# A change to a kernel

A Trainium2 kernel in raw Bass. Each change is traced through the code before it is run; then its result is given, and at the end why.

## The inputs

From the reference program:

~~~python
D_MODEL = 1024
BATCH = 1
SEQ = 512
DEPTH = 2
N_MIXERS = 2
N_Q_HEADS = 16
N_KV_HEADS = 2
HEAD_DIM = 64
QKV_DIM = (N_Q_HEADS + 2 * N_KV_HEADS) * HEAD_DIM
WINDOW = 128
ATTN_BLOCK = 128
N_REL_BUCKETS = 32
REL_MAX_DISTANCE = 128
CONV_DIM = D_MODEL
CONV_WIDTH = 3
N_GROUPS = 4
EXPERTS_PER_GROUP = 8
N_EXPERTS = N_GROUPS * EXPERTS_PER_GROUP
TOP_K_IN_GROUP = 2
EXPERT_FF = 512
MOE_BLOCK = 128
RMS_EPS = 1e-5
N_ATTN_LAYERS = (DEPTH + 1) // 2
N_CONV_LAYERS = DEPTH // 2
kernel_name = "hybrid_swa_shortconv_hmoe"
_drawn_inputs = setup_inputs
def setup_inputs(seed: int = 0) -> dict:
    key = jax.random.key(seed)
    ks = jax.random.split(key, 24)
    f32 = jnp.float32
    nrm = lambda k, shape, s: (jax.random.normal(k, shape, f32) * s)
    D = D_MODEL
    return {
        "x": nrm(ks[0], (BATCH, SEQ, D), 1.0),
        "norm_mix": 1.0 + nrm(ks[1], (DEPTH, D), 0.02),
        "norm_ffn": 1.0 + nrm(ks[2], (DEPTH, D), 0.02),
        "final_norm": 1.0 + nrm(ks[3], (D,), 0.02),
        "rel_bias": nrm(ks[4], (N_REL_BUCKETS, N_Q_HEADS), 0.5),
        "attn_w_qkv": nrm(ks[5], (N_ATTN_LAYERS, D, QKV_DIM), D ** -0.5),
        "attn_b_qkv": nrm(ks[6], (N_ATTN_LAYERS, QKV_DIM), 0.02),
        "attn_w_o": nrm(ks[7], (N_ATTN_LAYERS, N_Q_HEADS * HEAD_DIM, D), (N_Q_HEADS * HEAD_DIM) ** -0.5),
        "attn_b_o": nrm(ks[8], (N_ATTN_LAYERS, D), 0.02),
        "attn_sinks": nrm(ks[9], (N_ATTN_LAYERS, N_Q_HEADS), 1.0),
        "conv_w_in": nrm(ks[10], (N_CONV_LAYERS, D, 3 * CONV_DIM), D ** -0.5),
        "conv_w": nrm(ks[11], (N_CONV_LAYERS, CONV_WIDTH, CONV_DIM), CONV_WIDTH ** -0.5),
        "conv_w_out": nrm(ks[12], (N_CONV_LAYERS, CONV_DIM, D), CONV_DIM ** -0.5),
        "moe_w_group": nrm(ks[13], (DEPTH, D, N_GROUPS), D ** -0.5),
        "moe_b_group": nrm(ks[14], (DEPTH, N_GROUPS), 0.01),
        "moe_w_expert": nrm(ks[15], (DEPTH, D, N_EXPERTS), D ** -0.5),
        "moe_b_expert": nrm(ks[16], (DEPTH, N_EXPERTS), 0.01),
        "moe_w_gate_up": nrm(ks[17], (DEPTH, N_EXPERTS, D, 2 * EXPERT_FF), D ** -0.5),
        "moe_w_down": nrm(ks[18], (DEPTH, N_EXPERTS, EXPERT_FF, D), EXPERT_FF ** -0.5),
    }
def setup_inputs(seed=0):
    import zlib
    import numpy as np
    out = dict(_drawn_inputs(seed))
    spreads = {}
    factors = {}
    for name, (base, spread) in spreads.items():
        noise = np.random.default_rng([zlib.crc32(name.encode()), seed]).standard_normal(out[name].shape)
        drawn = base * np.exp(spread * noise) if base else spread * noise
        out[name] = __import__('jax').numpy.asarray(drawn.astype(out[name].dtype))
    for name, factor in factors.items():
        out[name] = (out[name] * factor).astype(out[name].dtype)
    return out
~~~

## The kernel

This version passes the check below. Parts that the changes do not touch are left out, as marked.

~~~python
from contextlib import ExitStack
import concourse.bass as bass
from concourse import mybir
P = 128
F32R = mybir.dt.float32r
F32 = mybir.dt.float32
I32 = mybir.dt.int32
U32 = mybir.dt.uint32
ALU = mybir.AluOpType
ACT = mybir.ActivationFunctionType
X = mybir.AxisListType.X
BLOCK = 64
BIG_SLOTS = 2
SMALL_SLOTS = 2
RMS_EPS = 1e-5
MASKED = -1e30
PAD = -3e38
WINDOW = 128
BUCKETS = 32
ARENA = 13328
MAX_DIST = 128
def bucket_bounds():
    import math
    import numpy as np
    exact = BUCKETS // 2
    d = np.arange(WINDOW)
    far = exact + (np.log(np.maximum(d, exact).astype(np.float32) / exact) / math.log(MAX_DIST / exact)
                   * (BUCKETS - exact)).astype(np.int32)
    b = np.where(d < exact, d, np.minimum(far, BUCKETS - 1))
    return [(k, int(d[b == k].min()), int(d[b == k].max())) for k in range(BUCKETS) if (b == k).any()]
def build_trunk(nc, x, norm_mix, norm_ffn, final_norm, rel_bias, w_qkv, b_qkv, w_o, b_o, sinks,
                w_in, conv_w, w_out, w_group, b_group, w_expert, b_expert, w_gate_up, w_down, out):
    _, T, D = x.shape
    TT, DT = T // P, D // P
    L, E = w_gate_up.shape[0], w_gate_up.shape[1]
    FF = w_down.shape[2]
    FT = FF // P
    NG = w_group.shape[2]
    EG = E // NG
    H = sinks.shape[1]
    HD = 64
    KV = (w_qkv.shape[2] - H * HD) // (2 * HD)
    HG = H // KV
    GP = 8
    NR = GP + E
    ROUNDS = T // BLOCK
    HALF = D // 2
    PAIRS = E // 2
    LAST_CUTS = 4
    NONE = 2 * T
    with ExitStack() as ctx:
        def sb(name, shape, dt=F32):
            return ctx.enter_context(nc.sbuf_tensor(name, shape, dt))
        def sem(name):
            return ctx.enter_context(nc.semaphore(name))
# ... lines 56 to 61 left out
        with ExitStack() as first:
            plain = {k: first.enter_context(nc.sbuf_tensor(k, shape, F32)) for k, shape in shared.items()}
        rounded = {k: sb(k + "_parts", shape, F32R) for k, shape in shared.items()}
        big, small, xr, xt, arena = (plain[k] for k in shared)
        h = sb("h", [P, TT, D])
        gain = sb("gain", [P, D])
        ident = sb("ident", [P, P])
        upper = sb("upper", [P, P])
        ones = sb("ones", [P, P])
# ... lines 71 to 84 left out
        ps = [ctx.enter_context(nc.psum_tensor(f"ps{i}", [P, 512], F32)) for i in range(8)]
        toeplitz = nc.dram_tensor("toeplitz", [H, 3 * P], F32, kind="Internal").ap()
        rows_dram = [nc.dram_tensor(f"rows{l}", [2 * NONE, HALF], F32, kind="Internal").ap() for l in range(L)]
        class Carve:
            def __init__(self, at=0):
                self.at = at
            def __call__(self, *shape):
                n = 1
                for s in shape:
                    n *= s
                a = arena[:, self.at:self.at + n]
                self.at += n
                assert self.at <= ARENA, self.at
                if len(shape) == 1:
                    return a
                names = "abcd"[:len(shape)]
                return a.rearrange(f"p ({' '.join(names)}) -> p {' '.join(names)}",
                                   **{k: s for k, s in zip(names[1:], shape[1:])})
# ... lines 103 to 124 left out
        def backwards(a):
            *lead, (step, n) = [list(x) for x in a.ap]
            return bass.AP(tensor=a.tensor, offset=a.offset + (n - 1) * step, ap=[*lead, [-step, n]])
        def parts(a):
            return bass.AP(tensor=rounded[a.tensor.name], offset=a.offset, ap=[list(x) for x in a.ap])
# ... lines 130 to 141 left out
        rt = cut(TT, 256)
        xg = cut(DT, 2 * BLOCK)
        silu = cut(2, FF)
# ... lines 145 to 147 left out
        x_high = cut(TT, D)
        y_rows = cut(2, HALF)
        dcol = cut(TT, 2)
        where_f = cut(2)
        where = cut(2).bitcast(I32)
        picked = rt.rearrange("p t c -> p (t c)")
        hid = gain[:].rearrange("p (j f) -> p j f", j=2)
        early = xt[:].rearrange("p (a k b) c -> p a k (b c)", a=2, k=2)
        stage = [early[:, 0], early[:, 1], late[:, 0], late[:, 1]]
        assert L == 2 and T == 512 and D == 1024 and HG == 8 and KV == 2
        x_in = [sem(f"x_in{t}") for t in range(TT)]
        rows_done = sem("rows_done")
        consts_ready = sem("consts_ready")
# ... lines 161 to 245 left out
        over = [Stage(f"o{l}") for l in range(L)]
        round_ready = [sem(f"round_ready{l}") for l in range(L)]
        over_in = [sem(f"over_in{l}") for l in range(L)]
        QUARTERS = 4
        QC = D // QUARTERS
        BIG_EXPERT = [2, 2 + E + QUARTERS + 1]
        BIG_CONV = 2 + E
        def big_slot(n):
            return n % BIG_SLOTS
        def big_loaded(eng, n, more=0):
            own = sum(big_slot(m) == big_slot(n) for m in range(BIG_CONV - 1, BIG_CONV + QUARTERS + 1) if m < n)
            eng.wait_ge(big_in[big_slot(n)], 16 * (n // BIG_SLOTS + 1 - own) + 16 * more)
        def down_slot(odd, j):
            return (late.rearrange("p a b c -> p (a b) c"), xt[:].rearrange("p (a b) c -> p a (b c)", a=FT))[j] \
                if odd else small[:, j]
        def down_loaded(eng, l, i, odd, j):
            eng.wait_ge(down_in[odd][j], 16 * (i + 1 + l * PAIRS // 2))
        CONV_SPLIT = DT
        KV_W = DT * 2 * KV * HD
        def query_weights(j):
            return big[:, 0, :, j * P:(j + 1) * P], \
                spare[:, KV_W + j % 2 * D:KV_W + (j % 2 + 1) * D].rearrange("p (k n) -> p k n", n=P)
        def queries(n):
            return big[:, 0, n, :].rearrange("p (j c) -> p j c", c=P)
        def key_value_weights():
            return [spare[:, a:a + KV_W].rearrange("p (k n) -> p k n", k=DT) for a in (0, 2 * KV_W)]
        def mix_weights(k):
            return big[:, 1, k, :], spare[:, k * D:(k + 1) * D]
        unit_scores = [scores[:, 0], scores[:, 1], big[:, 0, TT:TT + 2, :].rearrange("p a (b c) -> p (a b) c", c=2 * P)]
        def turned_bank(u, f):
            return ps[(4, 5, 7)[(4 * u + f) % 3]]
        CONV_W = DT * 3 * P
        def conv_weights(j):
            q = j * P // QC
            w = big[:, big_slot(BIG_CONV + q)].rearrange("p a b -> p (a b)")[:, 0:DT * 3 * QC].rearrange(
                "p (a n) -> p a n", n=QC)[:, :, j * P - q * QC:(j + 1) * P - q * QC]
            return w, spare[:, j % 2 * CONV_W:(j % 2 + 1) * CONV_W].rearrange("p (a n) -> p a n", n=P)
        def out_weights(k):
            at = 2 * CONV_W + k * D if k < 2 else (k - 2) * D
            return big[:, big_slot(BIG_CONV + QUARTERS), k, :], spare[:, at:at + D]
        def out_weights_wait(eng, k):
            if k >= 2:
                eng.wait_ge(gates_ps, DT - 1 if k < 5 else DT)
        block = ctx.enter_context(nc.Block())
        @block.sync
        def _(sp):
            def load_big(n, src, dst):
                sp.dma_start(dst, src).then_inc(big_in[big_slot(n)], 16)
            def load_experts_over(l):
                sp.wait_ge(route_ready, l + 1)
                most = sp.value_load(fullest[0:1, 0:1], min_val=0, max_val=T)
                with sp.If(most > BLOCK):
                    with sp.Fori(1, ROUNDS) as r:
                        with sp.If(most > r * BLOCK):
                            with sp.Fori(0, PAIRS) as i:
                                sp.wait_ge(over[l].selected, r * PAIRS + i + (1 - PAIRS))
                                for j in range(2):
                                    e = bass.ds(i * 2 + j, 1)
                                    sp.dma_start(big[:, j], w_gate_up[l, e, :, :].rearrange(
                                        "a (p k) n -> p (a k) n", p=P)).then_inc(over_in[l], 16)
                                    sp.dma_start(small[:, j], w_down[l, e, :, :].rearrange(
                                        "a (p k) n -> p (a k) n", p=P)).then_inc(over_in[l], 16)
                            sp.wait_ge(over[l].down_done, r * E)
                            sp.sem_inc(sp_mark, 1)
                        with sp.Else():
# ... lines 311 to 316 left out
            def load_up(l, es, free):
                for j in range(2):
                    n = BIG_EXPERT[l] + j
                    sp.wait_ge(*free[j])
                    load_big(n, w_gate_up[l, es[j], :, :].rearrange("a (p k) n -> p (a k) n", p=P),
                             big[:, big_slot(n)])
            def load_down(l, es, odd, free):
                for j in range(2):
                    sp.wait_ge(*free[j])
                    sp.dma_start(down_slot(odd, j), w_down[l, es[j], :, :].rearrange("a (p k) n -> p (a k) n", p=P))\
                        .then_inc(down_in[odd][j], 16)
            def load_experts(l, big_free, small_free):
                def experts_of(i):
                    return [bass.ds(i * 2 + j, 1) for j in range(2)]
                def after_up(i):
                    return [(main[l].gu_done, i * 2 - 1 + j) for j in range(2)]
                def after_down(i):
                    return [(main[l].down_done, i * 2 - 3 + j) for j in range(2)]
# ... lines 335 to 350 left out
            def load_rows(l):
                sp.wait_ge(rows_done, l + 1)
                for t in range(TT):
                    sp.dma_start(stage[t], rows_dram[l].rearrange("(k t p c) d -> t p k (c d)", k=2, p=P, c=2)[t])\
                        .then_inc(rows_in[t], 16)
# ... lines 356 to 361 left out
            load_big(0, w_qkv[0, :, 0:H * HD].rearrange("(k p) n -> p k n", p=P), big[:, 0])
            sp.dma_start(bo, b_o[0:1, :].to_broadcast([P, D])).then_inc(bo_in, 16)
            sp.wait_ge(toe_ready, 1)
            sp.dma_start(toeplitz, toe[0:H, :]).then_inc(toe_out, 16)
# ... lines 366 to 373 left out
            sp.dma_start(wr[:, :, GP:NR], w_expert[0].rearrange("(p k) n -> p k n", p=P)).then_inc(router_in[0], 16)
            sp.dma_start(br[:, 0:NG], b_group[0:1, :].to_broadcast([P, NG])).then_inc(router_in[0], 16)
            sp.dma_start(br[:, GP:NR], b_expert[0:1, :].to_broadcast([P, E])).then_inc(router_in[0], 16)
            load_experts(0, [(pT_ps, 4 * TT * KV), (mix_ps, 2 * TT)], [(mix_ps, 2 * TT), (mix_ps, 2 * TT)])
            load_experts_over(0)
# ... lines 379 to 403 left out
        def _(pool):
            nc.gpsimd.memset(eps[:], RMS_EPS).then_inc(eps_ready, 1)
            nc.gpsimd.memset(ident[:], 0.0).then_inc(pool_step, 1)
            nc.gpsimd.memset(ones[:], 1.0).then_inc(pool_step, 1)
            nc.gpsimd.iota(iota[:], [[1, BLOCK]], base=0, channel_multiplier=0,
                           allow_small_or_imprecise_dtypes=True).then_inc(consts_ready, 1)
            nc.gpsimd.iota(base[:], [[-P, TT]], base=NONE, channel_multiplier=-1,
                           allow_small_or_imprecise_dtypes=True).then_inc(consts_ready, 1)
            pool.wait_ge(pool_step, 2)
            nc.gpsimd.affine_select(out=ident[:], in_=ident[:], compare_op=ALU.not_equal, fill=1.0,
# ... lines 414 to 437 left out
            def scatter(S, l, j, i):
                pool.wait_ge(S.row_ready[j], i + 1)
                pool.sem_inc(pool_mark, 1)
                nc.gpsimd.indirect_dma_start(
                    out=rows_dram[l], out_offset=bass.IndirectOffsetOnAxis(ap=where[:, j:j + 1], axis=0),
                    in_=y_rows[:, j, :], in_offset=None,
                    bounds_check=2 * NONE - 1, oob_is_err=False).then_inc(S.scattered[j], 16)
            for l in range(L):
                S = main[l]
# ... lines 447 to 456 left out
                with pool.If(most > BLOCK):
                    with pool.Fori(1, ROUNDS) as r:
                        with pool.If(most > r * BLOCK):
                            with pool.Fori(0, PAIRS) as i:
                                for j in range(2):
                                    scatter(over[l], l, j, r * PAIRS + i - PAIRS)
                                for j in range(2):
                                    pool.wait_ge(over[l].scattered[j], (r * PAIRS + i + (1 - PAIRS)) * 16)
                        with pool.Else():
                            pool.nop()
# ... lines 467 to 474 left out
        def _(act):
            def load_gain(i):
                src = [norm_mix[0:1, :], norm_ffn[0:1, :], norm_mix[1:2, :], norm_ffn[1:2, :],
                       final_norm.rearrange("(a d) -> a d", a=1)][i]
                act.dma_start(gain[:], src.to_broadcast([P, D])).then_inc(gain_in, 16)
            def load_router(l):
                act.dma_start(wr[:, :, 0:NG], w_group[l].rearrange("(p k) n -> p k n", p=P)).then_inc(router_in[l], 16)
                act.dma_start(wr[:, :, GP:NR], w_expert[l].rearrange("(p k) n -> p k n", p=P)).then_inc(router_in[l], 16)
                act.dma_start(br[:, 0:NG], b_group[l:l + 1, :].to_broadcast([P, NG])).then_inc(router_in[l], 16)
                act.dma_start(br[:, GP:NR], b_expert[l:l + 1, :].to_broadcast([P, E])).then_inc(router_in[l], 16)
            def root(i, t):
                if i == 0:
                    act.wait_ge(x_in[t], 16)
                elif i % 2 == 1:
                    act.wait_ge(mix_used, TT * (i - 1) + 2 * t + 2)
                else:
                    act.wait_ge(h_ready, TT * (i // 2 - 1) + t + 1)
                nc.scalar.activation(x_high[:, t] if i % 2 else squares_at, h[:, t, :], ACT.Square,
                                     accum_out=ss[:, t:t + 1]).then_inc(squares, 1)
                act.wait_ge(squares, TT * i + t + 1)
                if i > 0:
                    act.wait_ge(xr_ready, TT * (i - 1) + t + 1)
                nc.scalar.activation(rstd[:, t:t + 1], ss[:, t:t + 1], ACT.Sqrt,
                                     bias=eps[:], scale=1.0 / D).then_inc(root_ready, 1)
            def take_turned(i, t):
                if i in (0, 2):
                    if i == 2 and t == 0:
                        act.wait_ge(h_ready, 2)
                    for half in range(2):
                        act.wait_ge(xt_ps, 8 * i + 2 * t + half + 1)
                        nc.scalar.activation(parts(xt[:, 4 * half:4 * half + 4, t * P:(t + 1) * P]),
                                             ps[(2 * t + half) % 4][:].rearrange("p (a b) -> p a b", b=P), ACT.Copy)\
                            .then_inc(xt_high, 1)
                    return
                act.wait_ge(xt_ps, 8 * i + 2 * t + 1)
                nc.scalar.activation(xt[:, 0:4, t * P:(t + 1) * P],
                                     ps[2 * t % 4][:].rearrange("p (a b) -> p a b", b=P), ACT.Copy).then_inc(xt_even, 1)
                nc.scalar.activation(parts(x_high[:, t]), xr[:, t, :], ACT.Copy).then_inc(x_high_ready, 1)
            def norm(i):
                for t in range(TT):
                    root(i, t)
                    if t >= 1 and i < 4:
                        take_turned(i, t - 1)
                if i < 4:
                    take_turned(i, TT - 1)
                    act.wait_ge(xr_ready, TT * (i + 1))
                if i in (0, 2):
                    load_gain(i + 1)
# ... lines 523 to 526 left out
            def split_high(w, high):
                nc.scalar.activation(parts(high), w, ACT.Copy).then_inc(w_high, 1)
            norm(0)
            big_loaded(act, 0)
# ... lines 531 to 535 left out
            nc.scalar.activation(keys[HD:P, 0, :], keys[0:HD, 0, :], ACT.Copy)
            nc.scalar.activation(keys[0:HD, 1, :], keys[HD:P, 1, :], ACT.Copy).then_inc(keys_ready, 1)
            def att_exp(u):
                b = u % 3
                act.wait_ge(peak_ready, u + 1)
                hi = P if u < KV else 2 * P
                nc.scalar.activation(sink_e[:, b, :], sink_e[:, b, :], ACT.Exp).then_inc(sink_ready, 1)
                for k in range(HG):
                    nc.scalar.activation(unit_scores[b][:, k, 0:hi], unit_scores[b][:, k, 0:hi], ACT.Exp,
                                         bias=peak[:, b, k:k + 1], accum_out=sums[:, b, k:k + 1])\
                        .then_inc(probs_ready, 1)
            def att_scale(u):
                b = u % 3
                hi = P if u < KV else 2 * P
                act.wait_ge(rden_ready, 2 * u + 2)
                for k in range(HG // 2, HG):
                    nc.scalar.activation(unit_scores[b][:, k, 0:hi], unit_scores[b][:, k, 0:hi], ACT.Copy,
                                         scale=rden[:, b, k:k + 1]).then_inc(scaled_act, 1)
            def att_turn(u):
                for f in range(4):
                    act.wait_ge(pT_ps, 4 * u + f + 1)
                    nc.scalar.activation(probsT[:, 2 * f:2 * f + 2],
                                         turned_bank(u, f)[:].rearrange("p (a c q) -> p a c q", a=2, c=2),
                                         ACT.Copy).then_inc(pT_ready, 1)
            def att_take_out(u):
                n, g = u // KV, u % KV
                act.wait_ge(o_ps, u + 1)
                nc.scalar.activation(parts(xt[:, 4 * g:4 * g + 4, n * P:(n + 1) * P]),
                                     ps[6][:].rearrange("p (a b) -> p a b", b=P), ACT.Copy).then_inc(oT_high, 1)
            U = TT * KV
            att_exp(0)
# ... lines 567 to 574 left out
            def router(l):
                act.wait_ge(shift_ready, 2 * l + 1)
                nc.scalar.activation(rt[:, :, 16:20], rt[:, :, 16:20], ACT.Exp).then_inc(exp_ready, 1)
                act.wait_ge(shift_ready, 2 * l + 2)
                nc.scalar.activation(rt[:, :, 20:21], rt[:, :, 20:21], ACT.Exp).then_inc(exp_ready, 1)
            def take_picked(S, i):
                act.wait_ge(S.gathered, i * 2 + 1)
                for half in range(2):
                    ins = nc.scalar.activation(picked[:, half * HALF:(half + 1) * HALF], ps[half][:], ACT.Copy)
                ins.then_inc(S.rows_taken, 1)
            def take(S, i):
                act.wait_ge(S.gathered, i * 2 + 2)
                for half in range(2):
                    ins = nc.scalar.activation(xg[:, 4 * half:4 * half + 4, :],
                                               ps[half][:].rearrange("p (a b) -> p a b", a=4), ACT.Copy)
                ins.then_inc(S.rows_taken, 1)
            def swish(S, n, j):
                act.wait_ge(S.gu_done, n + 1)
                nc.scalar.activation(silu[BLOCK:P, j, :], ps[2 + j][0:BLOCK, :], ACT.Silu).then_inc(S.silu_ready, 1)
            def take_hidden(S, n, j):
                act.wait_ge(S.turned, n + 1)
                nc.scalar.activation(hidT[:, j], ps[4 + j][:, 0:FT * BLOCK].rearrange("p (a b) -> p a b", a=FT),
                                     ACT.Copy).then_inc(S.hidT_ready, 1)
            def pair(S, i, last=False):
                for j in range(2):
                    swish(S, i * 2 + j, j)
                take_hidden(S, i * 2, 0)
                if not last:
                    take_picked(S, i + 1)
                take_hidden(S, i * 2 + 1, 1)
                if not last:
                    take(S, i + 1)
            def experts(l):
                S = main[l]
# ... lines 609 to 633 left out
            def split_conv(j):
                if j * P % QC == 0:
                    q = j * P // QC
                    act.wait_ge(conv_in[q % 2], 16 * 3 * (q // 2 + 1))
                if j >= 2:
                    act.wait_ge(gates_ps, j - 1)
                else:
                    act.wait_ge(rows_done, 1)
                split_high(*conv_weights(j))
            def split_out(ks):
                for k in ks:
                    out_weights_wait(act, k)
                    split_high(*out_weights(k))
# ... lines 647 to 652 left out
            for j in range(DT):
                act.wait_ge(gates_ps, j + 1)
                if j >= 2:
                    act.wait_ge(conv_ready, j - 1)
                nc.scalar.activation(c_gate[:, j % 2, :], ps[3 * (j % 2) + 1][:], ACT.Copy).then_inc(c_ready, 1)
                if j + 2 < DT:
                    split_conv(j + 2)
# ... lines 660 to 670 left out
        def _(pe):
            def turn_tile(i, t):
                pe.wait_ge(xr_ready, TT * i + t + 1)
                for half in range(2):
                    f = 2 * t + half
                    if f >= 4:
                        pe.wait_ge(xt_odd if half else xt_even, TT * i + (f - 4) // 2 + 1)
                    for a in range(4):
                        d = half * 4 + a
                        mm = nc.tensor.transpose(ps[f % 4][:, a * P:(a + 1) * P],
                                                 xr[:, t, d * P:(d + 1) * P], ident[:])
                    mm.then_inc(xt_ps, 1)
                if t == TT - 1:
                    pe.wait_ge(xt_even, TT * (i + 1))
                    pe.wait_ge(xt_odd, TT * (i + 1))
            def turn(i):
                for t in range(TT):
                    turn_tile(i, t)
            def split_product(bank, left, left_low, right, right_low, start, stop):
                for a, b in ((left, right), (left, right_low), (left_low, right)):
                    mm = nc.tensor.matmul(bank, parts(a), parts(b), start=start and a is left and b is right,
                                          stop=stop and a is left_low)
                return mm
# ... lines 694 to 720 left out
            U = TT * KV
# ... lines 722 to 771 left out
            for u in range(U):
# ... lines 773 to 775 left out
                att_out(u)
            def logits(l, t):
                if t == 0:
                    pe.wait_ge(router_in[l], 16 * (4 + (3 if l else 0)))
                pe.wait_ge(xt_even, TT * (2 * l + 1) + t + 1)
                pe.wait_ge(xt_odd, TT * (2 * l + 1) + t + 1)
                for d in range(DT):
                    mm = nc.tensor.matmul(ps[4][:, t * NR:(t + 1) * NR], xt[:, d, t * P:(t + 1) * P], wr[:, d, :],
                                          start=(d == 0), stop=(d == DT - 1))
                mm.then_inc(logits_ps, 1)
            def project(first, i, product):
                for t in range(TT):
                    for ks in ([range(5), range(5, DT)] if t == 0 else [range(DT)]):
                        for half in range(2):
                            f = 2 * t + half
                            if f >= 2:
                                pe.wait_ge(mix_used, first + f - 1)
                            for k in ks:
                                mm = product(ps[6 + f % 2][:], t, half, k)
                            if k == DT - 1:
                                mm.then_inc(mix_ps, 1)
                    if t >= 1:
                        turn_tile(i, t - 1)
                    if t >= 2:
                        logits(i // 2, t - 2)
                logits(i // 2, TT - 2)
                turn_tile(i, TT - 1)
                logits(i // 2, TT - 1)
            def attention_product(bank, t, half, k):
                if t == 0 and half == 0:
                    pe.wait_ge(wo_split, k + 1)
                w, high = mix_weights(k)
                cols = slice(half * HALF, (half + 1) * HALF)
                return split_product(bank, xt[:, k, t * P:(t + 1) * P], xt_low[:, k, t], high[:, cols], w[:, cols],
                                     k == 0, k == DT - 1)
            pe.wait_ge(oT_ready, U)
            project(0, 1, attention_product)
            def router(l):
                pe.wait_ge(mask_ready, l + 1)
                ranks = ps[5][:, 0:TT * E].rearrange("p (t e) -> p t e", e=E)
                nc.tensor.matmul(ranks[:, 0:TT], upper[:], rt[:, :, 224:256], start=True, stop=False)
                for t in range(TT - 1):
                    mm = nc.tensor.matmul(ranks[:, t + 1:TT], ones[:],
                                          rt[:, t:t + 1, 224:256].to_broadcast([P, TT - 1 - t, E]),
                                          start=False, stop=(t == TT - 2))
                mm.then_inc(rank_ps, 1)
                for t in range(TT):
                    mm = nc.tensor.matmul(ps[7][:, 0:E], ones[:], rt[:, t, 224:256], start=(t == 0), stop=(t == TT - 1))
                mm.then_inc(rank_ps, 1)
            def pick(S, i):
                pe.wait_ge(S.selected, i + 1)
                for t in range(TT):
                    for x in (x_high, xr):
                        for half in range(2):
                            mm = nc.tensor.matmul(ps[half][:], parts(sel[:, t].rearrange("p j s -> p (j s)")),
                                                  parts(x[:, t, half * HALF:(half + 1) * HALF]),
                                                  start=(t == 0 and x is x_high), stop=(t == TT - 1 and x is xr))
                mm.then_inc(S.gathered, 1)
            def turn_picked(S, i):
                for t in range(TT):
                    nc.tensor.matmul(ps[4][:, 0:2], parts(sel[:, t].rearrange("p j s -> p (j s)")), parts(dcol[:, t, :]),
                                     start=(t == 0), stop=(t == TT - 1))
                pe.wait_ge(S.rows_taken, i * 2 + 1)
                for d in range(DT):
                    mm = nc.tensor.transpose(ps[d // 4][:, (d % 4) * P:(d % 4 + 1) * P],
                                             picked[:, d * P:(d + 1) * P], ident[:])
                mm.then_inc(S.gathered, 1)
            def gate_up(S, j, w, cuts=None):
                for k in range(DT):
                    if cuts and k % (DT // LAST_CUTS) == 0:
                        pe.wait_ge(cuts[k * LAST_CUTS // DT], 16)
                    for half in range(2):
                        mm = nc.tensor.matmul(ps[2 + j][half * BLOCK:(half + 1) * BLOCK, :],
                                              xg[:, k, j * BLOCK:(j + 1) * BLOCK], w[:, k, half * FF:(half + 1) * FF],
                                              start=(k == 0), stop=(k == DT - 1))
                mm.then_inc(S.gu_done, 1)
            def turn_hidden(S, n, j):
                pe.wait_ge(S.hid_ready, n + 1)
                pe.sem_inc(pe_mark, 1)
                for k in range(FT):
                    mm = nc.tensor.transpose(ps[4 + j][:, k * BLOCK:(k + 1) * BLOCK],
                                             hid[BLOCK:P, j, k * P:(k + 1) * P], ident[BLOCK:P, BLOCK:P])
                mm.then_inc(S.turned, 1)
            def down(S, n, j, w):
                pe.wait_ge(S.hidT_ready, n + 1)
                for k in range(FT):
                    for half in range(2):
                        mm = nc.tensor.matmul(ps[6 + j][half * BLOCK:(half + 1) * BLOCK, :], hidT[:, j, k, :],
                                              w[:, k, half * HALF:(half + 1) * HALF],
                                              start=(k == 0), stop=(k == FT - 1))
                mm.then_inc(S.down_done, 1)
            def experts(l):
                S = main[l]
                b0 = BIG_EXPERT[l]
                pe.wait_ge(x_split, TT * (l + 1))
                pick(S, 0)
                turn_picked(S, 0)
                def up(i, j):
                    big_loaded(pe, b0 + j, i)
                    if j == 0:
                        pe.wait_ge(S.rows_taken, i * 2 + 2)
                    gate_up(S, j, big[:, big_slot(b0 + j)])
                def turn(m, odd, j):
                    turn_hidden(S, (m * 2 + odd) * 2 + j, j)
                def finish(m, odd, j):
                    down_loaded(pe, l, m, odd, j)
                    down(S, (m * 2 + odd) * 2 + j, j, down_slot(odd, j))
                def pair(m, odd):
                    i = m * 2 + odd
                    up(i, 0)
                    up(i, 1)
                    pe.wait_ge(S.where_ready, i + 1)
                    turn(m, odd, 0)
                    pick(S, i + 1)
                    finish(m, odd, 0)
                    turn(m, odd, 1)
                    turn_picked(S, i + 1)
                    finish(m, odd, 1)
# ... lines 894 to 905 left out
                with pe.If(most > BLOCK):
                    with pe.Fori(1, ROUNDS) as r:
                        with pe.If(most > r * BLOCK):
                            with pe.Fori(0, PAIRS) as i:
                                q = r * PAIRS + i - PAIRS
                                pick(over[l], q)
                                turn_picked(over[l], q)
                                pe.wait_ge(over[l].rows_taken, q * 2 + 2)
                                pe.wait_ge(over[l].where_ready, q + 1)
                                pe.wait_ge(over_in[l], (r * PAIRS + i + (1 - PAIRS)) * 64)
                                for j in range(2):
                                    gate_up(over[l], j, big[:, j])
                                for j in range(2):
                                    turn_hidden(over[l], q * 2 + j, j)
# ... lines 920 to 939 left out
            def conv_product(bank, t, half, k):
                if t == 0 and half == 0:
                    pe.wait_ge(w_split, CONV_SPLIT + DT + k + 1)
                w, high = out_weights(k)
                cols = slice(half * HALF, (half + 1) * HALF)
                rows = slice(t * P, (t + 1) * P)
                return split_product(bank, gated[:, k, rows], gated_low[:, k, rows], high[:, cols], w[:, cols],
                                     k == 0, k == DT - 1)
# ... lines 948 to 952 left out
        def _(dve):
            steps = [0]
            V = nc.vector
            def step(ins):
                ins.then_inc(dve_step, 1)
                steps[0] += 1
                dve.wait_ge(dve_step, steps[0])
            def norm_tile(i, t):
                dve.wait_ge(root_ready, TT * i + t + 1)
                step(V.reciprocal(rstd[:, t:t + 1], rstd[:, t:t + 1]))
                if t == 0:
                    dve.wait_ge(gain_in, 16 * (i + 1))
                out, hs, gs = xr[:, t, :], h[:, t, :], gain[:]
                if i in (1, 3):
                    out = out.rearrange("q (k p) -> q p k", p=P)
                    hs, gs = (a.rearrange("q (p k) -> q p k", p=P) for a in (hs, gs))
                V.scalar_tensor_tensor(out=out, in0=hs, scalar=rstd[:, t:t + 1],
                                       in1=gs, op0=ALU.mult, op1=ALU.mult).then_inc(xr_ready, 1)
            def take_turned(i, t):
                if i in (0, 2):
                    for half in range(2):
                        dve.wait_ge(xt_high, TT * i + 2 * t + half + 1)
                        ds = slice(4 * half, 4 * half + 4)
                        V.tensor_tensor(parts(xt_low[:, ds, t]), ps[(2 * t + half) % 4][:].rearrange(
                            "p (a b) -> p a b", b=P), parts(xt[:, ds, t * P:(t + 1) * P]), ALU.subtract)\
                            .then_inc(xt_odd if half else xt_even, 1)
                    return
                dve.wait_ge(xt_ps, 8 * i + 2 * t + 2)
                V.tensor_copy(xt[:, 4:8, t * P:(t + 1) * P],
                              ps[(2 * t + 1) % 4][:].rearrange("p (a b) -> p a b", b=P)).then_inc(xt_odd, 1)
            def norm(i, produce, ahead=False):
                if ahead:
                    produce(0)
                for t in range(TT):
                    if not ahead:
                        produce(t)
                    elif t + 1 < TT:
                        produce(t + 1)
                    norm_tile(i, t)
                    if t >= 1 and i < 4:
                        take_turned(i, t - 1)
                if i < 4:
                    take_turned(i, TT - 1)
            step(V.memset(toe[0:H, :], MASKED))
            norm(0, lambda t: dve.wait_ge(x_in[t], 16))
            dve.wait_ge(small_ps, 1)
            for b, lo, hi in bucket_bounds():
                x0, x1 = P - 1 + lo, P + hi
                ins = V.tensor_copy(toe[0:H, x0:x1], ps[6][0:H, b:b + 1].to_broadcast([H, x1 - x0]))
            ins.then_inc(toe_ready, 1)
            V.tensor_copy(bq, ps[6][:, BUCKETS:BUCKETS + DT + 2])
            step(V.tensor_copy(sink.rearrange("q g (p i) -> q g p i", p=2),
                               sink_row.rearrange("q (g i p) -> q g p i", g=KV, p=2)))
            def split_low(n, w, high):
                dve.wait_ge(w_high, n + 1)
                V.tensor_tensor(parts(w), w, parts(high), ALU.subtract).then_inc(w_split, 1)
# ... lines 1009 to 1011 left out
            for g in range(KV):
                half = slice(g * HD, (g + 1) * HD)
                ins = V.tensor_scalar(backwards(keys[half, g, :]), ps[4][half, :], bk[half, :], None, ALU.add)
            ins.then_inc(qk_ready, 1)
            dve.wait_ge(qk_ps, 2)
            V.tensor_scalar(backwards(valuesT), ps[5][:], bv, None, ALU.add).then_inc(qk_ready, 1)
# ... lines 1018 to 1027 left out
            U = TT * KV
            def att_bias(u):
# ... lines 1030 to 1033 left out
                for hh in range(HG):
# ... lines 1035 to 1037 left out
                    ins = V.tensor_tensor_reduce(unit_scores[b][:, k, 0:hi], ps[k // 2][:, (k % 2) * 2 * P:(k % 2) * 2 * P + hi],
                                                 bias[:, g, k, 0:hi], 1.0, PAD, ALU.add, ALU.max, peak[:, b, k:k + 1])
                    ins.then_inc(score_ready, 1)
                dve.wait_ge(score_ready, HG * (u + 1))
                step(V.tensor_tensor(peak[:, b, :], peak[:, b, :], sink[:, g, :], ALU.max))
# ... lines 1043 to 1058 left out
            def att_take_out(u):
                n, g = u // KV, u % KV
                dve.wait_ge(oT_high, u + 1)
                V.tensor_tensor(parts(xt_low[:, 4 * g:4 * g + 4, n]), ps[6][:].rearrange("p (a b) -> p a b", b=P),
                                parts(xt[:, 4 * g:4 * g + 4, n * P:(n + 1) * P]), ALU.subtract).then_inc(oT_ready, 1)
# ... lines 1064 to 1071 left out
            att_take_out(U - 1)
            dve.wait_ge(h_biased, TT)
            def add_mix(l):
                def add(t):
                    for half in range(2):
                        f = 2 * t + half
                        dve.wait_ge(mix_ps, 2 * TT * l + f + 1)
                        hs = h[:, t, half * HALF:(half + 1) * HALF]
                        V.tensor_tensor(hs, ps[6 + f % 2][:], hs, ALU.add).then_inc(mix_used, 1)
                    dve.wait_ge(mix_used, 2 * TT * l + 2 * t + 2)
                return add
            def add_rows(l):
                def add(t):
                    dve.wait_ge(rows_in[t], 16 * (l + 1))
                    step(V.scalar_tensor_tensor(out=h[:, t, :], in0=stage[t][:, 0, :], scalar=gate1[:, t:t + 1],
                                                in1=h[:, t, :], op0=ALU.mult, op1=ALU.add))
                    V.scalar_tensor_tensor(out=h[:, t, :], in0=stage[t][:, 1, :], scalar=gate2[:, t:t + 1],
                                           in1=h[:, t, :], op0=ALU.mult, op1=ALU.add).then_inc(h_ready, 1)
                    dve.wait_ge(h_ready, TT * l + t + 1)
                return add
            def router(l):
# ... lines 1093 to 1098 left out
                i1, i2 = rt[:, :, 29:30], rt[:, :, 30:31]
                prod = rt[:, :, 132:164]
                ig, em = rt[:, :, 104:112], rt[:, :, 112:120]
                idx = rt[:, :, 120:128].bitcast(U32)
                gs, s2 = rt[:, :, 128:129], rt[:, :, 129:130]
                m2 = rt[:, :, 192:224]
                m12 = rt[:, :, 224:256]
                io = iota[:, 0:E].unsqueeze(1).to_broadcast([P, TT, E])
                dve.wait_ge(logits_ps, TT * (l + 1))
                step(V.tensor_tensor(lg, ps[4][:, 0:TT * NR].rearrange("p (t n) -> p t n", t=TT),
                                     br[:].unsqueeze(1).to_broadcast([P, TT, NR]), ALU.add))
                for t in range(TT):
                    ins = V.max(gm[:, t, :], gp[:, t, :])
# ... lines 1112 to 1135 left out
                step(V.tensor_tensor(m12, io, i1.to_broadcast([P, TT, E]), ALU.is_equal))
                V.tensor_tensor(m12, m12, m2, ALU.add).then_inc(mask_ready, 1)
                dve.wait_ge(mask_ready, l + 1)
                V.scalar_tensor_tensor(out=dest[:], in0=m2, scalar=-float(T),
# ... lines 1140 to 1155 left out
            def select(S, pair_at):
                ranks = rank[:, :, pair_at]
                V.tensor_tensor(parts(sel), iota[:].unsqueeze(1).unsqueeze(1).to_broadcast([P, TT, 2, BLOCK]),
                                ranks.unsqueeze(3).to_broadcast([P, TT, 2, BLOCK]), ALU.is_equal)
                V.tensor_copy(parts(dcol), dest[:, :, pair_at]).then_inc(S.selected, 1)
            def hidden(S, n, j):
                dve.wait_ge(S.silu_ready, n + 1)
                V.tensor_tensor(hid[BLOCK:P, j, :].rearrange("q (k p) -> q p k", p=P),
                                silu[BLOCK:P, j, :].rearrange("q (p k) -> q p k", p=P),
                                ps[2 + j][BLOCK:P, :].rearrange("q (p k) -> q p k", p=P), ALU.mult)\
                    .then_inc(S.hid_ready, 1)
            def find_rows(S, i, taken=None):
                dve.wait_ge(S.gathered, i * 2 + 2)
                if taken is not None:
                    dve.wait_ge(S.row_ready[0], taken)
                for j in range(2):
                    for c in range(2):
                        ins = V.tensor_scalar(where_f[c * BLOCK:(c + 1) * BLOCK, j:j + 1],
                                              ps[4][j * BLOCK:(j + 1) * BLOCK, j:j + 1], -2.0, float(2 * NONE + c),
                                              ALU.mult, ALU.add)
                ins.then_inc(S.where_ready, 1)
            def take_rows(S, n, i, j, free=None):
                dve.wait_ge(S.down_done, n + 1)
                if j == 0:
                    dve.wait_ge(S.where_ready, i + 1)
                    if free is not None:
                        for b in range(2):
                            dve.wait_ge(S.scattered[b], free)
                    V.tensor_copy(where, where_f)
                V.tensor_copy(y_rows[:, j, :], ps[6 + j][:]).then_inc(S.row_ready[j], 1)
            def experts(l):
                S = main[l]
                find_rows(S, 0)
                def pair(i, free, last=False):
                    if not last:
                        select(S, bass.ds(i * 2 + 2, 2))
                    hidden(S, i * 2, 0)
                    hidden(S, i * 2 + 1, 1)
                    take_rows(S, i * 2, i, 0, free)
                    if not last:
                        find_rows(S, i + 1, i + 1)
                    take_rows(S, i * 2 + 1, i, 1)
# ... lines 1198 to 1203 left out
                with dve.If(most > BLOCK):
                    for j in range(2):
                        dve.wait_ge(S.scattered[j], 16 * PAIRS)
                    with dve.Fori(1, ROUNDS) as r:
                        with dve.If(most > r * BLOCK):
# ... lines 1209 to 1211 left out
                            with dve.Fori(0, PAIRS) as i:
# ... lines 1213 to 1219 left out
                                for j in range(2):
                                    dve.wait_ge(over[l].scattered[j], (q + 1) * 16)
                        with dve.Else():
                            dve.nop()
# ... lines 1224 to 1258 left out
_INS = ['x', 'norm_mix', 'norm_ffn', 'final_norm', 'rel_bias', 'attn_w_qkv', 'attn_b_qkv', 'attn_w_o',
        'attn_b_o', 'attn_sinks', 'conv_w_in', 'conv_w', 'conv_w_out', 'moe_w_group', 'moe_b_group',
        'moe_w_expert', 'moe_b_expert', 'moe_w_gate_up', 'moe_w_down']
_OUT = ((1, 512, 1024), 'float32')
def kernel(**inputs):
# ... lines 1264 to 1269 left out
    for name in _INS:
        a = _np.ascontiguousarray(inputs[name])
        arrays[f"in_{name}_dram"] = a
        args.append(nc.dram_tensor(f"in_{name}_dram", a.shape, _mybir.dt.from_np(a.dtype), kind="ExternalInput").ap())
    args.append(nc.dram_tensor("out_dram", _OUT[0], _mybir.dt.from_np(_np.dtype(_OUT[1])), kind="ExternalOutput").ap())
# ... lines 1275 to 1278 left out
~~~

## The check

Each version is built for the chip and then run in the instruction-level simulator with its race detector on. The run must end, and the outputs must be finite and agree with the reference within bounds. A version can fail by a data race, a semaphore race, a deadlock, NaN or inf, wrong values, a read of memory that it has not written, or a refusal by the build. The simulator fills memory that was never written with NaN and refuses most reads of bytes that still belong to an earlier tile.

## Change 1, to the kernel above

~~~diff
--- before.py
+++ after.py
@@ -151,6 +151,7 @@
         where_f = cut(2)
         where = cut(2).bitcast(I32)
         picked = rt.rearrange("p t c -> p (t c)")
+        marks = silu.rearrange("p a b -> p (a b)")[:, 0:TT * E].rearrange("p (t e) -> p t e", e=E)
         hid = gain[:].rearrange("p (j f) -> p j f", j=2)
         early = xt[:].rearrange("p (a k b) c -> p a k (b c)", a=2, k=2)
         stage = [early[:, 0], early[:, 1], late[:, 0], late[:, 1]]
@@ -512,8 +513,10 @@
                 nc.scalar.activation(parts(x_high[:, t]), xr[:, t, :], ACT.Copy).then_inc(x_high_ready, 1)
             def norm(i):
                 for t in range(TT):
+                    if t >= 1 and i in (1, 3):
+                        take_turned(i, t - 1)
                     root(i, t)
-                    if t >= 1 and i < 4:
+                    if t >= 1 and i in (0, 2):
                         take_turned(i, t - 1)
                 if i < 4:
                     take_turned(i, TT - 1)
@@ -578,16 +581,16 @@
                 act.wait_ge(shift_ready, 2 * l + 2)
                 nc.scalar.activation(rt[:, :, 20:21], rt[:, :, 20:21], ACT.Exp).then_inc(exp_ready, 1)
             def take_picked(S, i):
-                act.wait_ge(S.gathered, i * 2 + 1)
+                act.wait_ge(S.gathered, i * 3 + 1)
                 for half in range(2):
-                    ins = nc.scalar.activation(picked[:, half * HALF:(half + 1) * HALF], ps[half][:], ACT.Copy)
-                ins.then_inc(S.rows_taken, 1)
+                    nc.scalar.activation(picked[:, half * HALF:(half + 1) * HALF], ps[half][:], ACT.Copy)\
+                        .then_inc(S.rows_taken, 1)
             def take(S, i):
-                act.wait_ge(S.gathered, i * 2 + 2)
                 for half in range(2):
-                    ins = nc.scalar.activation(xg[:, 4 * half:4 * half + 4, :],
-                                               ps[half][:].rearrange("p (a b) -> p a b", a=4), ACT.Copy)
-                ins.then_inc(S.rows_taken, 1)
+                    act.wait_ge(S.gathered, i * 3 + half + 2)
+                    nc.scalar.activation(xg[:, 4 * half:4 * half + 4, :],
+                                         ps[half][:].rearrange("p (a b) -> p a b", a=4), ACT.Copy)\
+                        .then_inc(S.rows_taken, 1)
             def swish(S, n, j):
                 act.wait_ge(S.gu_done, n + 1)
                 nc.scalar.activation(silu[BLOCK:P, j, :], ps[2 + j][0:BLOCK, :], ACT.Silu).then_inc(S.silu_ready, 1)
@@ -783,6 +786,10 @@
                     mm = nc.tensor.matmul(ps[4][:, t * NR:(t + 1) * NR], xt[:, d, t * P:(t + 1) * P], wr[:, d, :],
                                           start=(d == 0), stop=(d == DT - 1))
                 mm.then_inc(logits_ps, 1)
+            def keep_busy(n):
+                for _ in range(n):
+                    nc.tensor.matmul(ps[5][:], ident[:], ident[:].unsqueeze(1).to_broadcast([P, 4, P]),
+                                     start=True, stop=True)
             def project(first, i, product):
                 for t in range(TT):
                     for ks in ([range(5), range(5, DT)] if t == 0 else [range(DT)]):
@@ -794,13 +801,14 @@
                                 mm = product(ps[6 + f % 2][:], t, half, k)
                             if k == DT - 1:
                                 mm.then_inc(mix_ps, 1)
+                            if t >= 1 and half == 0:
+                                turn_tile(i, t - 1)
                     if t >= 1:
-                        turn_tile(i, t - 1)
-                    if t >= 2:
-                        logits(i // 2, t - 2)
-                logits(i // 2, TT - 2)
+                        logits(i // 2, t - 1)
+                keep_busy(3)
                 turn_tile(i, TT - 1)
                 logits(i // 2, TT - 1)
+                keep_busy(5)
             def attention_product(bank, t, half, k):
                 if t == 0 and half == 0:
                     pe.wait_ge(wo_split, k + 1)
@@ -813,14 +821,15 @@
             def router(l):
                 pe.wait_ge(mask_ready, l + 1)
                 ranks = ps[5][:, 0:TT * E].rearrange("p (t e) -> p t e", e=E)
-                nc.tensor.matmul(ranks[:, 0:TT], upper[:], rt[:, :, 224:256], start=True, stop=False)
+                nc.tensor.matmul(ranks[:, 0:TT], upper[:], marks, start=True, stop=False)
                 for t in range(TT - 1):
                     mm = nc.tensor.matmul(ranks[:, t + 1:TT], ones[:],
-                                          rt[:, t:t + 1, 224:256].to_broadcast([P, TT - 1 - t, E]),
+                                          marks[:, t:t + 1, :].to_broadcast([P, TT - 1 - t, E]),
                                           start=False, stop=(t == TT - 2))
                 mm.then_inc(rank_ps, 1)
+            def count(l):
                 for t in range(TT):
-                    mm = nc.tensor.matmul(ps[7][:, 0:E], ones[:], rt[:, t, 224:256], start=(t == 0), stop=(t == TT - 1))
+                    mm = nc.tensor.matmul(ps[7][:, 0:E], ones[:], marks[:, t, :], start=(t == 0), stop=(t == TT - 1))
                 mm.then_inc(rank_ps, 1)
             def pick(S, i):
                 pe.wait_ge(S.selected, i + 1)
@@ -835,11 +844,13 @@
                 for t in range(TT):
                     nc.tensor.matmul(ps[4][:, 0:2], parts(sel[:, t].rearrange("p j s -> p (j s)")), parts(dcol[:, t, :]),
                                      start=(t == 0), stop=(t == TT - 1))
-                pe.wait_ge(S.rows_taken, i * 2 + 1)
                 for d in range(DT):
+                    if d % 4 == 0:
+                        pe.wait_ge(S.rows_taken, i * 4 + d // 4 + 1)
                     mm = nc.tensor.transpose(ps[d // 4][:, (d % 4) * P:(d % 4 + 1) * P],
                                              picked[:, d * P:(d + 1) * P], ident[:])
-                mm.then_inc(S.gathered, 1)
+                    if d % 4 == 3:
+                        mm.then_inc(S.gathered, 1)
             def gate_up(S, j, w, cuts=None):
                 for k in range(DT):
                     if cuts and k % (DT // LAST_CUTS) == 0:
@@ -869,11 +880,12 @@
                 b0 = BIG_EXPERT[l]
                 pe.wait_ge(x_split, TT * (l + 1))
                 pick(S, 0)
+                count(l)
                 turn_picked(S, 0)
                 def up(i, j):
                     big_loaded(pe, b0 + j, i)
                     if j == 0:
-                        pe.wait_ge(S.rows_taken, i * 2 + 2)
+                        pe.wait_ge(S.rows_taken, i * 4 + 4)
                     gate_up(S, j, big[:, big_slot(b0 + j)])
                 def turn(m, odd, j):
                     turn_hidden(S, (m * 2 + odd) * 2 + j, j)
@@ -910,7 +922,7 @@
                                 q = r * PAIRS + i - PAIRS
                                 pick(over[l], q)
                                 turn_picked(over[l], q)
-                                pe.wait_ge(over[l].rows_taken, q * 2 + 2)
+                                pe.wait_ge(over[l].rows_taken, q * 4 + 4)
                                 pe.wait_ge(over[l].where_ready, q + 1)
                                 pe.wait_ge(over_in[l], (r * PAIRS + i + (1 - PAIRS)) * 64)
                                 for j in range(2):
@@ -989,7 +1001,7 @@
                     elif t + 1 < TT:
                         produce(t + 1)
                     norm_tile(i, t)
-                    if t >= 1 and i < 4:
+                    if t >= 1 and i in (0, 2):
                         take_turned(i, t - 1)
                 if i < 4:
                     take_turned(i, TT - 1)
@@ -1075,6 +1087,8 @@
                 def add(t):
                     for half in range(2):
                         f = 2 * t + half
+                        if half == 1 and t >= 1:
+                            take_turned(2 * l + 1, t - 1)
                         dve.wait_ge(mix_ps, 2 * TT * l + f + 1)
                         hs = h[:, t, half * HALF:(half + 1) * HALF]
                         V.tensor_tensor(hs, ps[6 + f % 2][:], hs, ALU.add).then_inc(mix_used, 1)
@@ -1102,7 +1116,7 @@
                 idx = rt[:, :, 120:128].bitcast(U32)
                 gs, s2 = rt[:, :, 128:129], rt[:, :, 129:130]
                 m2 = rt[:, :, 192:224]
-                m12 = rt[:, :, 224:256]
+                m12 = marks
                 io = iota[:, 0:E].unsqueeze(1).to_broadcast([P, TT, E])
                 dve.wait_ge(logits_ps, TT * (l + 1))
                 step(V.tensor_tensor(lg, ps[4][:, 0:TT * NR].rearrange("p (t n) -> p t n", t=TT),
@@ -1165,7 +1179,7 @@
                                 ps[2 + j][BLOCK:P, :].rearrange("q (p k) -> q p k", p=P), ALU.mult)\
                     .then_inc(S.hid_ready, 1)
             def find_rows(S, i, taken=None):
-                dve.wait_ge(S.gathered, i * 2 + 2)
+                dve.wait_ge(S.gathered, i * 3 + 3)
                 if taken is not None:
                     dve.wait_ge(S.row_ready[0], taken)
                 for j in range(2):
~~~

### Trace

1. The hunks, in order.
- `marks`: a view of `silu`, the first 4*32 = 128 words per partition, shape [128,4,32].
- ACT `norm`: for i in (1,3), `take_turned(i, t-1)` moves ahead of `root(i, t)`.
- ACT `take_picked`/`take`: `gathered` now counts 3 per pair, `rows_taken` 4 per pair.
- PE `keep_busy`: matmuls of `ident` into the whole of `ps[5]`.
- `project`: `turn_tile(i,t-1)` runs after half 0 of tile t, and `logits(t-1)` after half 1.
- PE `router`: ranks read `marks`. `count(l)` is split off and called after `pick(S,0)`; it writes `ps[7]`.
- `turn_picked`: a wait and an increment per four transposes. `up` and the overflow loop wait for 4 per pair.
- DVE: `take_turned` moves into `add_mix` for odd norms, `m12 = marks`, and `find_rows` waits for 3i+3.

2. Semaphores of a pair. `pick` adds one to `gathered`, and d=3 and d=7 add one each. For i=0: pick gives 1, and `take_picked` waits 1. Its first copy raises `rows_taken` to 1, and d=0 waits 0*4+0+1 = 1. The second copy gives 2, and d=4 waits 2. `take` waits 2 and 3 and raises `rows_taken` to 3 and 4; `up(0,0)` waits 4. For i=7: `gathered` starts at 21, the waits are 22, 23, 24; `rows_taken` waits are 29, 30 and 32. For i=15: 46, 47, 48 and 61, 62, 64. The overflow q uses the same formulas on its own semaphores. The arithmetic agrees everywhere it is printed.

3. Do the finer waits free the right bytes? Transposes d=0..3 read `picked[:, 0:512]` and write `ps[0]`. Both are settled by the first copy, which wrote that half from that bank. d=4..7 use the other half and `ps[1]`. ACT may read `ps[0]` while PE writes `ps[1]`: different banks, no collision. `find_rows` at 3i+3 covers the earlier `ps[4]` product as well as the last reads of `sel` and `dcol`, so the next `select` may overwrite them.

4. Can `take(i+1)` overwrite `xg` too early? In `pair`, both `up` calls precede `turn_picked(S, i + 1)` on PE. The Trainium skill states that MATMULs start and complete in program order, so `gathered` from the new pair proves that the old `gate_up` reads are over. The next `pick` into `ps[0]`/`ps[1]` follows `up(i,0)`, which waited 4i+4, so `take(i)` had left both banks.

5. Who writes `marks` before PE reads it? DVE writes all of it with `is_equal`, then adds `m2` with `.then_inc(mask_ready, 1)`; PE waits `mask_ready, l + 1`. Do earlier products still read that part of the arena? DVE first waits `logits_ps, TT * (l + 1)`, and the final logits follow every product on PE. In layer 1, old silu bytes were written by ACT and read by DVE `hidden` after `silu_ready`, before this router, with DVE's own `step` waits between.

6. Can `swish` destroy `marks` before `count`? `swish` waits `gu_done`, raised by `gate_up`, which PE issues after `count(l)` and `turn_picked(S,0)`. In-order matmul completion closes it. The old location would have been unsafe for a later count: `picked` is `rt`, and `take_picked` may write it as soon as `pick` finishes. The new location removes that overlap. Does `late`, filled by early down loads, lie on silu? Both are live through the expert phase, so an overlap would spoil that phase itself; the carve of `late` is left out.

7. Does moving `count` make a cycle? `pick(S,0)` waits for `S.selected`, and `count` gives the second `rank_ps`. A DVE wait for the second increment placed before the first select would hang. The rank consumer and the initial select lie in left-out lines. The two increments were already separate, one for ranks and one for counts, which permits selecting first; the printed lines show no wait on the second one before it. No cycle is shown.

8. `ps[7]` itself: `count` follows `pick`, whose selection follows all `add_mix` reads on DVE. The later `down` for j=1 writes `ps[7]` after `hidT_ready`, which depends on DVE `hidden`, after the DVE router. The left-out consumer decides the exact read, but no printed line places it later.

9. `project` with i=1, DVE running `produce(t)` then `norm_tile(t)`. t=0: products f=0,1, adds 1 and 2, `norm_tile(0)` gives `xr_ready` 5. t=1: product f=2 waits `mix_used` 1; then `turn_tile(1,0)` waits 5 and raises `xt_ps` to 10. DVE adds half 0, waits 8+0+2 = 10 and takes. PE product f=3 waits `mix_used` 2, already met. DVE adds half 1. ACT takes tile 0 at `xt_ps` 9, then `root(1,1)` waits `mix_used` 4. No cycle. `logits(0,0)` waits `xt_even` and `xt_odd` 5, both given.

10. t=3: after product f=6, `turn_tile(1,2)` uses banks 0 and 1 and waits 5 on each take semaphore; tile 0 was taken. DVE waits 8+4+2 = 14. After f=7 and logits 2, PE issues `keep_busy(3)`, then `turn_tile(1,3)` waits `xr_ready` 8. Its final waits of 8 are met by the takes after the loops on ACT and DVE. Layer 1 shifts these by two norms.

11. What if `ahead=True` serves the odd norms? `produce(1)` would then wait for a turned tile 0 before `norm_tile(0)`, a deadlock. The calls are left out, so this stays an unproved risk. The default is `ahead=False`, and the old PE sequence would also have stalled its turn behind the next add under `ahead`.

12. Does the earlier take overwrite a live left operand? `attention_product` reads columns of tile t from `xt`; takes write tile t-1. `xt_ps` for t-1 is raised after all products of t-1, so those reads are over. `x_high[:, t-1]` and the squares in `x_high[:, t]` are distinct slices.

13. `keep_busy`: moving width is 4*128 = 512 fp32, one bank, output in PSUM, both operands SBUF; the 512-column limit holds. Before project 0, PE waits `oT_ready, U`, after the turned banks were drained. Before project 1's filler, the products have consumed `gated`; the left-out conv lines hold the reads of `ps[5]`. Ranks later start with `start=True`, so the filler's has_written bits are cleared and its data in the rank columns is overwritten. No output uses the filler. `logits` starts in `ps[4]` clear bits only, leaving earlier finished columns' data.

14. The printed semaphore counts, bank reuse and operand lifetimes close. The riskiest new access is the delayed `marks` read in `count`, closed by `swish` waiting on `gu_done` behind `count` on PE. The remaining doubt is in left-out waits: the second `rank_ps` wait and the choice of `ahead`, both of which could only hang. A pass is forecast.

Verdict before the run: it passes the check (chance of passing: 83 in 100).

### Result

The version passed the check. It also gave the right result on a Trainium2 chip.

## Why change 1 passed

A near version failed with a data race:

~~~text
RaceCondition: Single-core race (core 0)
WRITE(arena) without proper synchronization with prior op READ(arena) which is PE instruction #767, but this WRITE is only synchronized with PE instructions through #766.
Prior Instruction I-2372 :  PE Matmult out=[dt.float32@ps7_set:[[512, 128], [1, 32]]] in=[dt.float32@arena_set+4320:[[13328, 128], [1, 32]], dt.float32@ones_set:[[128, 128], [1, 128]]] start_tensor_calc=True stop_tensor_calc=False tile_size=(128, 128) tile_position=(0, 0) 
[cut]
~~~

From that version to this one:

~~~diff
--- before.py
+++ after.py
@@ -152,4 +152,5 @@
         where = cut(2).bitcast(I32)
         picked = rt.rearrange("p t c -> p (t c)")
+        marks = silu.rearrange("p a b -> p (a b)")[:, 0:TT * E].rearrange("p (t e) -> p t e", e=E)
         hid = gain[:].rearrange("p (j f) -> p j f", j=2)
         early = xt[:].rearrange("p (a k b) c -> p a k (b c)", a=2, k=2)
@@ -821,13 +822,13 @@
                 pe.wait_ge(mask_ready, l + 1)
                 ranks = ps[5][:, 0:TT * E].rearrange("p (t e) -> p t e", e=E)
-                nc.tensor.matmul(ranks[:, 0:TT], upper[:], rt[:, :, 224:256], start=True, stop=False)
+                nc.tensor.matmul(ranks[:, 0:TT], upper[:], marks, start=True, stop=False)
                 for t in range(TT - 1):
                     mm = nc.tensor.matmul(ranks[:, t + 1:TT], ones[:],
-                                          rt[:, t:t + 1, 224:256].to_broadcast([P, TT - 1 - t, E]),
+                                          marks[:, t:t + 1, :].to_broadcast([P, TT - 1 - t, E]),
                                           start=False, stop=(t == TT - 2))
                 mm.then_inc(rank_ps, 1)
             def count(l):
                 for t in range(TT):
-                    mm = nc.tensor.matmul(ps[7][:, 0:E], ones[:], rt[:, t, 224:256], start=(t == 0), stop=(t == TT - 1))
+                    mm = nc.tensor.matmul(ps[7][:, 0:E], ones[:], marks[:, t, :], start=(t == 0), stop=(t == TT - 1))
                 mm.then_inc(rank_ps, 1)
             def pick(S, i):
@@ -1116,5 +1117,5 @@
                 gs, s2 = rt[:, :, 128:129], rt[:, :, 129:130]
                 m2 = rt[:, :, 192:224]
-                m12 = rt[:, :, 224:256]
+                m12 = marks
                 io = iota[:, 0:E].unsqueeze(1).to_broadcast([P, TT, E])
                 dve.wait_ge(logits_ps, TT * (l + 1))
~~~

The easiest place to break was `count(l)`, which now runs on PE after `pick(S, 0)`. `take_picked` waits only for `S.gathered` at `i * 3 + 1`, which is 1 for pair 0 and is raised by `pick`'s last matmul. That wait says nothing of the count matmuls queued behind it.

In the near version those matmuls read `rt[:, t, 224:256]`, and `picked` is all of `rt`. The message fits: PE #767 writes `ps7` with start True and stop False, which is `count` at t=0, and the write is ordered only through #766. The writer is not named; it is likely the first copy of `take_picked`, whose columns 0 to 511 include 224 to 255.

Here hunks 1, 2 and 3 put `m12` and its readers into `marks`, 128 words of `silu`. The printed overwriter of `silu` is `swish`, behind `act.wait_ge(S.gu_done, n + 1)`. `gate_up` raises that after `count`, and the Trainium skill says matmuls complete in program order.

Before the change, `router` held the count matmuls ahead of `pick`, so `gathered` covered them. The deciding rule, that a wait orders only what precedes its increment, comes from the code and the message.

The trace in hindsight. The forecast was right. Step 6 decided it: it closed `marks` by `gu_done` and named the old location's race, "as soon as `pick` finishes", which the near version's message bears out.

Step 14 is false in "The remaining doubt is in left-out waits: the second `rank_ps` wait and the choice of `ahead`, both of which could only hang". The trace left five doubts: also `late` in step 6, the `ps[7]` reader in step 8 and the conv reads of `ps[5]` in step 13. An overlap or an unordered reader there would race or corrupt rather than hang.

The counts in steps 2, 9 and 10 recompute. Steps 6, 7, 8, 11 and 13 rested partly on left-out lines. The pass settles those doubts for the checked inputs: no hang and no reported race.

To carry over. When a read is moved behind an increment on its engine, check every later writer of those bytes, through each alias, that is released by that increment; where nothing else orders such a writer behind the read, change the bytes, the wait or the place of the increment.
